# A change to a kernel

A Trainium2 kernel in Tile. Each change is traced through the code before it is run; then its result is given, and at the end why.

## The inputs

From the reference program:

~~~python
D_MODEL = 1024
BATCH = 1
SEQ = 1024
DEPTH = 1
CHUNK = 64
N_BRANCH = 4
BRANCH_W = D_MODEL // N_BRANCH
RMS_EPS = 1e-6
NEG_BIG = -1e30
LOG_FLOOR = 1e-30
HG_HEADS = 4
HG_DK = 128
HG_DV = BRANCH_W // HG_HEADS
POOL_WINDOWS = (2, 4, 8, 16)
POOL_GROUP = BRANCH_W // len(POOL_WINDOWS)
SA_HEADS = 4
SA_DH = BRANCH_W // SA_HEADS
IDX_HEADS = 8
IDX_DH = 64
TOPK_MAX = 256
Q_BLOCK = 128
N_MEM = 256
MEM_HEADS = 4
MEM_DH = BRANCH_W // MEM_HEADS
D_FF = -(-8 * D_MODEL // (3 * 256)) * 256
SPLIT_SIZES = (HG_HEADS * HG_DK, HG_HEADS * HG_DK, BRANCH_W, BRANCH_W,
               BRANCH_W,
               SA_HEADS * SA_DH, SA_DH, SA_DH,
               IDX_HEADS * IDX_DH, IDX_DH, IDX_HEADS,
               MEM_HEADS * MEM_DH)
N_IN = sum(SPLIT_SIZES)
kernel_name = "hybrid_hgrn2_pool_dsa_memxattn_block"
F32 = jnp.float32
_drawn_inputs = setup_inputs
def setup_inputs(seed: int = 0) -> dict:
    key = jax.random.key(seed)
    ks = jax.random.split(key, 18)
    L, D = DEPTH, D_MODEL
    nrm = lambda k, shape, fan: jax.random.normal(k, shape, F32) * (fan ** -0.5)
    gain = lambda k, shape: 1.0 + 0.1 * jax.random.normal(k, shape, F32)
    return {
        "x": jax.random.normal(ks[0], (BATCH, SEQ, D), F32),
        "mem": jax.random.normal(ks[1], (BATCH, N_MEM, D), F32),
        "lb_logits": jax.random.normal(ks[2], (L, HG_HEADS * HG_DK), F32),
        "w_in": nrm(ks[3], (L, D, N_IN), D),
        "w_gate": nrm(ks[4], (L, N_BRANCH, D, D), D),
        "w_branch": nrm(ks[5], (L, N_BRANCH, BRANCH_W, D), BRANCH_W),
        "w_out": nrm(ks[6], (L, D, D), D),
        "hgrn_norm": gain(ks[7], (L, BRANCH_W)),
        "pool_w": nrm(ks[8], (L, len(POOL_WINDOWS), POOL_GROUP, POOL_GROUP), POOL_GROUP),
        "pool_scale": gain(ks[9], (L, BRANCH_W)),
        "w_mem_kv": nrm(ks[10], (L, D, 2 * MEM_HEADS * MEM_DH), D),
        "norm_mem": gain(ks[11], (L, D)),
        "norm_mix_pre": gain(ks[12], (L, D)),
        "norm_mix_post": gain(ks[13], (L, D)),
        "norm_ffn_pre": gain(ks[14], (L, D)),
        "norm_ffn_post": gain(ks[15], (L, D)),
        "w_ffn_gate_up": nrm(ks[16], (L, D, 2 * D_FF), D),
        "w_ffn_down": nrm(ks[17], (L, D_FF, D), D_FF),
    }
def setup_inputs(seed=0):
    import zlib
    import numpy as np
    out = dict(_drawn_inputs(seed))
    spreads = {}
    factors = {'norm_mem': 4.606, 'hgrn_norm': 3.432, 'pool_scale': 2.802}
    for name, (base, spread) in spreads.items():
        noise = np.random.default_rng([zlib.crc32(name.encode()), seed]).standard_normal(out[name].shape)
        drawn = base * np.exp(spread * noise) if base else spread * noise
        out[name] = __import__('jax').numpy.asarray(drawn.astype(out[name].dtype))
    for name, factor in factors.items():
        out[name] = (out[name] * factor).astype(out[name].dtype)
    return out
~~~

## The kernel

This version passes the check below. Parts that the changes do not touch are left out, as marked.

~~~python
from contextlib import ExitStack
import numpy as np
import concourse.bass as bass
import concourse.tile as tile
from concourse import mybir
from concourse.masks import make_identity
from concourse._compat import with_exitstack
F32 = mybir.dt.float32
F32R = mybir.dt.float32r
U8 = mybir.dt.uint8
AF = mybir.ActivationFunctionType
OP = mybir.AluOpType
AX = mybir.AxisListType
D = 1024
T = 1024
HT = 512
NK = D // 128
CH = 64
N_IN = 3016
D_FF = 2816
EPS = 1e-6
NEG = -1e30
POOL_K = (3, 7)
DROPPED = -3e38
C_HQ, C_HF, C_HI, C_HG, C_PZ = 0, 512, 1024, 1280, 1536
C_SQ, C_SK, C_SV, C_IQ, C_IK, C_IW, C_MQ = 1792, 2048, 2112, 2176, 2688, 2752, 2760
BR_A, BR_B, BR_C, BR_M = 0, 1, 2, 3
@with_exitstack
def tile_hybrid_block(ctx, tc, x, x_t, mem_t, cols, w_in, w_gate, w_branch, w_out, hgrn_norm,
# ... lines 30 to 35 left out
    sb = ctx.enter_context(tc.tile_pool(name="sb", bufs=1))
    ps = ctx.enter_context(tc.tile_pool(name="ps", bufs=1, space=bass.MemoryType.PSUM))
    dr = ctx.enter_context(tc.tile_pool(name="dr", bufs=1, space=bass.MemoryType.DRAM))
    CLASSES = {"b16": 5, "b8": 4, "b4": 6, "t2": 3, "pj": 2}
    def st(shape, dt=F32, name=None, bufs=1, tag=None):
        return sb.tile(shape, dt, name=name, tag=tag or name, bufs=CLASSES.get(tag, bufs))
    PSUM_BUFS = {"A": 4, "B": 2, "C": 2}
    def pt(tag):
        return ps.tile([128, 512], F32, name="ps" + tag, tag="ps" + tag, bufs=PSUM_BUFS[tag])
    def f32(ap):
        return ap.bitcast(F32)
    dma = nc.sync.dma_start
    def debug(name, ap):
        if dbg is not None and name in dbg:
            dma(dbg[name], ap)
# ... lines 51 to 53 left out
    def bcast_row(src, n):
        return bass.AP(tensor=src.tensor, offset=src.offset, ap=[[0, 128], [1, n]])
    masks = st([128, 6, 32], U8, name="masks")
    def build_masks():
        for l in range(6):
            m = st([128, 128], name="mtmp", tag="t2")
# ... lines 60 to 71 left out
            for r in range(4):
                rs = slice(32 * r, 32 * r + 32)
                nc.vector.tensor_copy(masks[rs, l, :], m[rs, rs])
    biasc = st([128, 256], name="biasc")
    invc = st([128, 2, 16], name="invc")
    def build_consts():
        nc.gpsimd.memset(biasc, 0.0)
        nc.gpsimd.memset(biasc[0:64, 192:256], NEG)
        for g in range(4):
            w = 2 << g
            r0 = 64 * (g % 2)
            nc.gpsimd.memset(invc[r0:r0 + 64, g // 2, :], 1.0 / w)
            for t in range(w - 1):
                nc.gpsimd.memset(invc[r0:r0 + 64, g // 2, t:t + 1], 1.0 / (t + 1))
        for z in (hstate, zhalo, att, att32):
            nc.gpsimd.memset(z, 0.0)
# ... lines 88 to 92 left out
    poolw = st([128, 2, 2, 128], F32R, name="poolw")
    def load_small():
        dma(hgain, bcast_row(hgrn_norm, 256))
        lg = st([128, 8], name="lg")
# ... lines 97 to 113 left out
    h1d = [dr.tile([128, D], F32, name=f"h1d{i}", tag=f"h1d{i}") for i in range(8)]
    skd = st([128, 2, T], F32R, name="skd", tag="b8")
    ikh = dr.tile([128, 2, HT], F32, name="ikh", tag="ikh")
    mkd = dr.tile([128, 2, 2, 256], F32, name="mkd", tag="mkd")
    vgd = dr.tile([128, 2, 4, 256], F32, name="vgd", tag="vgd")
# ... lines 119 to 125 left out
    att32 = st([128, 4, 32], name="att32")
    def copy(o, i):
        nc.scalar.activation(o, i, AF.Copy)
    def split_ps(p, hi, lo):
        nc.scalar.activation(hi, p, AF.Copy)
        nc.vector.tensor_tensor(lo, p, f32(hi), op=OP.subtract)
    def twice_silu(o, t, p):
        nc.scalar.activation(t, p, AF.Tanh, scale=0.5)
        nc.vector.scalar_tensor_tensor(o, t, 1.0, p, op0=OP.add, op1=OP.mult)
    def pow_half(ms, w=1):
        r = st([128, 8], name="rstd", bufs=6)
        nc.gpsimd.tensor_tensor(r[:, 0:w], ms, mhalf[:, 0:w], op=OP.pow)
        return r
    def rstd_of(ss, n, w=1):
        ms = st([128, 8], name="ms", bufs=6)
        nc.vector.tensor_scalar(ms[:, 0:w], ss, 1.0 / n, EPS, op0=OP.mult, op1=OP.add)
        return pow_half(ms[:, 0:w], w)
    def mean_eps(ss):
        ms = st([128, 1], name="mse", bufs=10)
        nc.vector.tensor_scalar(ms, ss, 1.0 / D, EPS, op0=OP.mult, op1=OP.add)
        return ms
    def rstd_two(ms0, s1):
        ms = st([128, 8], name="ms", bufs=6)
        nc.vector.tensor_scalar(ms[:, 0:1], s1, 1.0 / D, ms0, op0=OP.mult, op1=OP.add)
        return pow_half(ms[:, 0:1])
    def square_sum(src, junk, name="ss"):
        ss = st([128, 1], name=name, bufs=10)
        nc.scalar.activation(junk, src, AF.Square, accum_out=ss)
        return ss
    def norm_gain(dst, src, gain, junk=None):
        ss = square_sum(src, dst if junk is None else junk)
        r = rstd_of(ss, D)
        nc.vector.scalar_tensor_tensor(dst, src, r[:, 0:1], gain, op0=OP.mult, op1=OP.mult)
    def transpose_in(xn, hi, lo, c0, tag):
        for g in range(2):
            p = pt(tag)
            pv = p.rearrange("p (a b) -> p a b", a=4)
            for a in range(4):
                k = 4 * g + a
                nc.tensor.transpose(pv[:, a, :], xn[:, k * 128:(k + 1) * 128], ident)
            split_ps(pv, hi[:, 4 * g:4 * g + 4, c0:c0 + 128], lo[:, 4 * g:4 * g + 4, c0:c0 + 128])
    side = []
    side_tag = ["A"]
    def spt():
        return pt(side_tag[0])
    def step_side():
        for e in list(side):
            for _ in range(e[1]):
                if next(e[0], "end") == "end":
                    side.remove(e)
                    break
    def start(gen, rate=1):
        e = [gen, rate]
        side.append(e)
        return e
    def need(e):
        if e in side:
            for _ in e[0]:
                pass
            side.remove(e)
    class Unit:
        def __init__(self, loads, shape, mm, evac=None, pre=None, proj=None):
            self.loads, self.shape, self.mm, self.evac = loads, shape, mm, evac
            self.pre, self.proj, self.hold, self.pieces = pre, proj, 0, 1
        def load(self):
            a, b = self.shape
            raw = st([128, 1024], name="raw", bufs=3)
            self.raw = raw[:, 0:a * b].rearrange("p (a b) -> p a b", a=a)
            for c0, c1, src in self.loads:
                dma(self.raw[:, :, c0:c1], src)
        def pload(self):
            if self.proj is not None:
                self.praw = st([128, 2, 128], name="praw", bufs=3)
                dma(self.praw, self.proj)
        def split(self):
            a, b = self.shape
            hi = st([128, 1024], F32R, name="wh", bufs=3)
            lo = st([128, 1024], F32R, name="wl", bufs=3)
            self.hi = hi[:, 0:a * b].rearrange("p (a b) -> p a b", a=a)
            self.lo = lo[:, 0:a * b].rearrange("p (a b) -> p a b", a=a)
            n = a // self.pieces
            for k in range(0, a, n):
                r = slice(k, k + n)
                eng = nc.vector if k % (2 * n) else nc.gpsimd
                nc.scalar.activation(self.hi[:, r], self.raw[:, r], AF.Copy)
                eng.tensor_tensor(self.lo[:, r], self.raw[:, r], f32(self.hi[:, r]), op=OP.subtract)
        def psplit(self):
            if self.proj is not None:
                pj = st([128, 2, 2, 128], F32R, name="pjw", tag="pj")
                self.phi, self.plo = pj[:, 0], pj[:, 1]
                nc.scalar.activation(self.phi, self.praw, AF.Copy)
                nc.gpsimd.tensor_tensor(self.plo, self.praw, f32(self.phi), op=OP.subtract)
    def kview(w, k0, nk, c0, n):
        return bass.AP(tensor=w.tensor, offset=w.offset + k0 * 128 * w.shape[1] + c0,
                       ap=[[w.shape[1], 128], [128 * w.shape[1], nk], [1, n]])
    def fm_mm(u, p, xh, xl, n=HT, whi=None, wlo=None, nk=NK, n0=0):
        whi = u.hi if whi is None else whi
        wlo = u.lo if wlo is None else wlo
        ns = slice(n0, n)
        for k in range(nk):
            nc.tensor.matmul(p[:, ns], whi[:, k, :], xh[:, k, ns], start=(k == 0), stop=False)
            nc.tensor.matmul(p[:, ns], whi[:, k, :], xl[:, k, ns], start=False, stop=False)
            nc.tensor.matmul(p[:, ns], wlo[:, k, :], xh[:, k, ns], start=False, stop=(k == nk - 1))
    def fm_unit(w, cols, evac, x_of, n=HT, pre=None, tag="B"):
        loads, o = [], 0
        for c, wd in cols:
            loads.append((o, o + wd, kview(w, 0, NK, c, wd)))
            o += wd
        def mm(u):
            u.p = pt(tag)
            fm_mm(u, u.p, *x_of(), n)
        return Unit(loads, (NK, 128), mm, evac and (lambda u: evac(u.p)), pre=pre)
    def by_token_halves(u0, u1, x_of):
        ev0, ev1 = u0.evac, u1.evac
        def mm0(u):
            u.p = pt("B")
        def mm1(u):
            u.p = pt("B")
            for n0 in (0, 256):
                for v in (u0, u1):
                    fm_mm(v, v.p, *x_of(), n0 + 256, n0=n0)
        u0.mm, u1.mm, u1.hold = mm0, mm1, 1
        u0.evac, u1.evac = None, lambda u: [ev0(u0), ev1(u1)]
    def tm_units(w, ktiles, k0, cols, xT_of, tags, evac, pre=None, defer=0):
        acc, res, waiting = [], [], []
        n = sum(wd for _, wd in cols)
        nu = ktiles // 2
        for ui in range(nu):
            loads, o = [], 0
            for c, wd in cols:
                loads.append((o, o + wd, kview(w, k0 + 2 * ui, 2, c, wd)))
                o += wd
            def mm(u, ui=ui):
                if ui == 0:
                    acc.extend(pt(t) for t in tags)
                xh, xl = xT_of()
                waiting.append((ui, u))
                if nu - defer <= ui < nu - 1:
                    return
                for t in range(4):
                    ts_ = slice(t * 128, (t + 1) * 128)
                    for vi, v in waiting:
                        for a in range(2):
                            k = 2 * vi + a
                            e = k == ktiles - 1
                            nc.tensor.matmul(acc[t][:, 0:n], xh[:, k, ts_], v.hi[:, a, :], start=(k == 0), stop=False)
                            nc.tensor.matmul(acc[t][:, 0:n], xh[:, k, ts_], v.lo[:, a, :], start=False, stop=False)
                            nc.tensor.matmul(acc[t][:, 0:n], xl[:, k, ts_], v.hi[:, a, :], start=False, stop=e)
                    if defer and ui == nu - 1:
                        evac(acc[t], t)
                waiting.clear()
            def end(u):
                for t in range(4):
                    evac(acc[t], t)
            u = Unit(loads, (2, n), mm, end if ui == nu - 1 and not defer else None, pre=pre if ui == 0 else None)
            u.hold = max(0, ui - (nu - defer)) if defer else 0
            res.append(u)
        return res
    prog = []
    def run():
        units = [e for e in prog if isinstance(e, Unit)]
        n = len(units)
        prog[0](lambda j: units[j].load())
        done = [0, 0]
        def advance(i):
            while done[0] < min(n, i + 3):
                units[done[0]].split()
                done[0] += 1
                if done[0] + 2 < n:
                    units[done[0] + 2].load()
            while done[1] < min(n, i + 2):
                units[done[1]].psplit()
                done[1] += 1
                if done[1] + 2 < n:
                    units[done[1] + 2].pload()
        i = 0
        for e in prog[1:]:
            if not isinstance(e, Unit):
                e()
                continue
            if e.pre is not None:
                e.pre()
            advance(i - e.hold)
            e.mm(e)
            step_side()
            if e.evac is not None:
                e.evac(e)
            i += 1
    S = {}
    def mem_front(load):
        mh, ml = S["memT"] = (st([128, NK, 256], F32R, name="memh", tag="b8"),
                              st([128, NK, 256], F32R, name="meml", tag="b8"))
        mt = st([128, NK, 256], name="memx", tag="b8")
        def load_mem(a, b):
            dma(mt[:, a:b], mem_t[a * 128:b * 128, :].rearrange("(k p) t -> p k t", p=128))
        dma(colt, cols)
        S["xts"] = [load_xt(0, k) for k in range(0, NK, 2)]
        load_mem(0, 4)
        load(0)
        load_mem(4, 8)
        load(1)
        load(2)
        nc.vector.memset(ones, 1.0)
        nc.vector.memset(mhalf, -0.5)
        make_identity(nc, ident)
        S["u0gen"] = uT_gen0()
        next(S["u0gen"])
        for k in range(NK):
            g = g_mem[:, k:k + 1]
            nc.scalar.activation(mh[:, k], mt[:, k], AF.Identity, scale=g)
            nc.vector.scalar_tensor_tensor(ml[:, k], mt[:, k], g, f32(mh[:, k]), op0=OP.mult, op1=OP.subtract)
        S["mt"] = mt
    def mem_rstd():
        mt = S["mt"]
        nc.scalar.activation(mt, mt, AF.Square)
        for w in (4, 2, 1):
            nc.vector.tensor_tensor(mt[:, 0:w], mt[:, 0:w], mt[:, w:2 * w], op=OP.add)
        S["mrstd"] = st([128, 256], name="mrstd", tag="t2")
        copy(S["mrstd"], rstd_rows(mt[:, 0], "C")[:, 0:256])
    def rstd_rows(acc, tag):
        n = acc.shape[-1] // 128
        p = pt(tag)
        for t in range(n):
            nc.tensor.matmul(p[:, t:t + 1], acc[:, t * 128:(t + 1) * 128], ones[:, 0:1], start=True, stop=True)
        return to_rows(rstd_of(p[:, 0:n], D, n), n, pt(tag))
    def to_rows(rs, n, p):
        for t in range(n):
            nc.tensor.matmul(p[:, t * 128:(t + 1) * 128], rs[:, t:t + 1].to_broadcast([128, 128]), ident,
                             start=True, stop=True)
        return p
    def ev_mk(c):
        def f(p):
            if c == 0:
                S["mkt"] = st([128, 2, 2, 256], F32R, name="mkt", tag="b4")
            mk = st([128, 256], name="mk", tag="t2")
            nc.vector.tensor_tensor(mk, p[:, 0:256], S["mrstd"], op=OP.mult)
            split_ps(mk, S["mkt"][:, c, 0, :], S["mkt"][:, c, 1, :])
            if c == 1:
                dma(mkd, f32(S["mkt"]))
        return f
    def ev_mv(c):
        def f(p):
            mvT = st([128, 256], name="mvT", tag="t2")
            nc.vector.tensor_tensor(mvT, p[:, 0:256], S["mrstd"], op=OP.mult)
            q = pt("C")
            for t in range(2):
                nc.tensor.transpose(q[:, t * 128:(t + 1) * 128], mvT[:, t * 128:(t + 1) * 128], ident)
            copy(mvt[:, :, c * 128:(c + 1) * 128], q[:, 0:256].rearrange("p (a b) -> p a b", a=2))
        return f
    def load_x(i):
        xt = st([128, D], name="xt", tag="b4")
        dma(xt, x[i * 128:(i + 1) * 128, :])
        return xt
    def load_xt(h, k):
        xt = st([128, 2, HT], name="xt2", tag="b4")
        dma(xt, x_t[k * 128:(k + 2) * 128, h * HT:(h + 1) * HT].rearrange("(k p) t -> p k t", p=128))
        return xt
    def uT_alloc():
        S["uT"] = (st([128, NK, HT], F32R, name="uTh", tag="b16"), st([128, NK, HT], F32R, name="uTl", tag="b16"))
    def uT_pair(xt, k, r):
        hi, lo = S["uT"]
        for a in range(2):
            u = xt[:, a]
            nc.vector.scalar_tensor_tensor(u, u, g_pre[:, k + a:k + a + 1], r, op0=OP.mult, op1=OP.mult)
            copy(hi[:, k + a], u)
            eng = nc.gpsimd if k + a in POOL_K else nc.vector
            eng.tensor_tensor(lo[:, k + a], u, f32(hi[:, k + a]), op=OP.subtract)
    def uT_gen0():
        uT_alloc()
        part = []
        for k in range(4):
            sq = st([128, 2, HT], name="xsq", tag="b4")
            acc = st([128, HT], name="xss", tag="t2")
            nc.scalar.activation(sq, S["xts"][k], AF.Square)
            eng = nc.gpsimd if k < 2 else nc.vector
            eng.tensor_tensor(acc, sq[:, 0], sq[:, 1], op=OP.add)
            part.append(acc)
            if k % 2:
                eng.tensor_tensor(part[k - 1], part[k - 1], acc, op=OP.add)
        nc.vector.tensor_tensor(part[0], part[0], part[2], op=OP.add)
        yield
        r = rstd_rows(part[0], "C")
        yield
        for k in range(0, NK, 2):
            uT_pair(S["xts"][k // 2], k, r)
            if k % 4:
                yield
    def rows1():
        rs = st([128, 4], name="xrs")
        for t in range(4):
            xt = load_x(4 + t)
            r = rstd_of(square_sum(xt, xt), D)
            nc.vector.tensor_copy(rs[:, t:t + 1], r[:, 0:1])
        yield
        copy(rrow, to_rows(rs, 4, spt()))
    def uT_gen1():
        uT_alloc()
        xts = [load_xt(1, 0)]
        for k in range(0, NK, 2):
            if k + 2 < NK:
                xts.append(load_xt(1, k + 2))
            uT_pair(xts[k // 2], k, rrow)
            yield
    def ikd_alloc(h):
        S["ikd"] = st([128, 2, T], F32R, name="ikd", tag="b8")
        if h == 1:
            dma(f32(S["ikd"][:, :, 0:HT]), ikh)
    def ev_skik(h):
        def f(p):
            ikd = S["ikd"]
            c = slice(h * HT, (h + 1) * HT)
            copy(skd[0:64, 0, c], p[0:64])
            copy(ikd[64:128, 0, c], p[64:128])
            nc.vector.tensor_tensor(skd[0:64, 1, c], p[0:64], f32(skd[0:64, 0, c]), op=OP.subtract)
            nc.vector.tensor_tensor(ikd[64:128, 1, c], p[64:128], f32(ikd[64:128, 0, c]), op=OP.subtract)
            dma(f32(skd[64:128, :, c]), f32(skd[0:64, :, c]))
            dma(f32(ikd[0:64, :, c]), f32(ikd[64:128, :, c]))
            if h == 0:
                dma(ikh, f32(ikd[:, :, 0:HT]))
        return f
    def stack_evac(p):
        q = st([128, 2, HT], F32R, name="qst", tag="b4")
        lo = st([128, HT], F32R, name="qlo", tag="t2")
        copy(q[0:64, 0, :], p[0:64])
        copy(q[64:128, 1, :], p[64:128])
        nc.vector.tensor_tensor(lo[0:64], p[0:64], f32(q[0:64, 0, :]), op=OP.subtract)
        nc.vector.tensor_tensor(lo[64:128], p[64:128], f32(q[64:128, 1, :]), op=OP.subtract)
        dma(f32(q[64:128, 0, :]), f32(lo[0:64]))
        dma(f32(q[0:64, 1, :]), f32(lo[64:128]))
        return q
    def ev_iq(h, c):
        def f(p):
            if c == 0:
                score_alloc(h)
            need(S.get(("score", h, c - 2)))
            for g in S.get(("memgen", h), []) if h == 0 else []:
                need(g)
            q = stack_evac(p)
            S["score", h, c] = start(score_gen(h, c, q), 1)
        return f
    def ev_sq(h, c):
        def f(p):
            S["sq", h, c] = stack_evac(p)
        return f
    def score_alloc(h):
        if h == 0:
            t = st([128, 896], name="sc0", tag="b4")
            S["sc", 2], S["sc", 3] = t[:, 0:384], t[:, 384:896]
        else:
            S["sc", 4] = st([128, 768], name="sc4", tag="pj")[:, 0:640]
            S["sc", 5] = st([128, 768], name="sc5", tag="pj")
            t = st([128, 1920], name="sc6", tag="b8")
            S["sc", 6], S["sc", 7] = t[:, 0:896], t[:, 896:1920]
    def score_gen(h, c, q):
        ikd = S["ikd"]
        yield
        for i in ((2, 3) if h == 0 else (4, 5, 6, 7)):
            L = (i + 1) * 128
            sc = S["sc", i]
            tc0 = (i % 4) * 128
            for o in range(0, L, 512):
                n = min(512, L - o)
                for a in range(2):
                    p = spt()
                    nc.tensor.matmul(p[:, 0:n], q[:, a, tc0:tc0 + 128], ikd[:, 0, o:o + n], start=True, stop=False)
                    nc.tensor.matmul(p[:, 0:n], q[:, a, tc0:tc0 + 128], ikd[:, 1, o:o + n], start=False, stop=True)
                    r = st([128, HT], name="relu", tag="t2")
                    nc.scalar.activation(r[:, 0:n], p[:, 0:n], AF.Relu)
                    w = iwt[:, i, 2 * c + a:2 * c + a + 1]
                    if c == 0 and a == 0:
                        nc.vector.tensor_scalar(sc[:, o:o + n], r[:, 0:n], w, None, op0=OP.mult)
                    else:
                        nc.vector.scalar_tensor_tensor(sc[:, o:o + n], r[:, 0:n], w, sc[:, o:o + n],
                                                       op0=OP.mult, op1=OP.add)
            if c == 3:
                nc.vector.memset(sc[0:64, L - 64:L], NEG)
            yield
    def topk_gen(h, budget):
        while any(("score", h, c) not in S or S["score", h, c] in side for c in range(4)):
            yield
        spent = 0.0
        for i in ((2, 3) if h == 0 else (4, 5, 6, 7)):
            sc = S["sc", i]
            L = (i + 1) * 128
            debug(f"sc{i}", sc)
            for r in range(32):
                m8 = st([128, 8], name="m8", bufs=3)
                nc.vector.max(m8, sc)
                nc.vector.match_replace(sc, m8, sc, DROPPED)
                spent += 2 * (L * 1.04e-3 + 0.07)
                if spent > budget:
                    spent -= budget
                    yield
            nc.vector.tensor_scalar(sc, sc, 0.66 * DROPPED, NEG, op0=OP.is_gt, op1=OP.mult)
            S["bias", i] = sc
    def yT_out(on, y, t):
        p = spt()
        for c in range(2):
            nc.tensor.transpose(p[:, c * 128:(c + 1) * 128], on[:, c * 128:(c + 1) * 128], ident)
        pv = p[:, 0:256].rearrange("p (a b) -> p a b", a=2)
        split_ps(pv, y[:, 0, :, t * 128:(t + 1) * 128], y[:, 1, :, t * 128:(t + 1) * 128])
    def dsa_gen(h):
        y = S["yc", h] = st([128, 2, 2, HT], F32R, name="yc", tag="b8")
        for t in range(4):
            i = 4 * h + t
            L = (i + 1) * 128
            if i >= 2:
                while ("bias", i) not in S:
                    yield
            bias = biasc[:, 256 - L:256] if i < 2 else S["bias", i]
            onacc = st([128, 4, 64], name="on", bufs=2)
            nh = 2 if L <= 512 else 1
            for h0 in range(0, 4, nh):
                P = st([128, nh, T // nh], name="P", tag="b4")
                mx = st([128, 4], name="mx", bufs=3)
                sm = st([128, 2], name="sm", bufs=3)
                for j in range(nh):
                    hd = h0 + j
                    q = S["sq", h, hd // 2][:, hd % 2, t * 128:(t + 1) * 128]
                    npc = 0
                    for o in range(0, L, 512):
                        n = min(512, L - o)
                        p = spt()
                        nc.tensor.matmul(p[:, 0:n], q, skd[:, 0, o:o + n], start=True, stop=False)
# ... lines 550 to 560 left out
                PT = st([128, 8, 128], name="PT", tag="b4")
                todo = [(j, b) for j in range(nh) for b in range(i + 1)]
                for g in range(0, len(todo), 4):
                    m = min(4, len(todo) - g)
                    p = spt()
                    for a in range(m):
                        j, b = todo[g + a]
                        nc.tensor.transpose(p[:, a * 128:(a + 1) * 128], P[:, j, b * 128:(b + 1) * 128], ident)
                    copy(PT[:, g:g + m, :], p[:, 0:m * 128].rearrange("p (a b) -> p a b", a=m))
                yield
                po = spt()
# ... lines 572 to 583 left out
    def ev_mq(h, c):
        def f(p):
            q = st([128, 2, HT], F32R, name="mqs", tag="b4")
            split_ps(p, q[:, 0, :], q[:, 1, :])
            S["mq", h, c] = q
            if c == 1:
                S["memgen", h] = [start(mem_gen(h, (0, 2)), 1), start(mem_gen(h, (1, 3), 1), 1)]
        return f
    def mem_gen(h, tiles, lag=0):
# ... lines 593 to 596 left out
        for t in tiles:
            tt = slice(t * 128, (t + 1) * 128)
            P = st([128, 4, 256], name="P", tag="b4")
            sums = st([128, 4], name="sums", bufs=3)
            mx = st([128, 8], name="mmx", bufs=2)
            for a in range(2):
# ... lines 603 to 605 left out
                for c in range(2):
                    q = S["mq", h, c]
                    nc.tensor.matmul(pv[:, c, :], q[r, 0, tt], mkt[r, c, 0, :], start=True, stop=False)
                    nc.tensor.matmul(pv[:, c, :], q[r, 0, tt], mkt[r, c, 1, :], start=False, stop=False)
# ... lines 610 to 617 left out
            PT = st([128, 8, 128], name="PT", tag="b4")
            for g in range(2):
                p = spt()
                for a in range(4):
                    hd, nb = 2 * g + a // 2, a % 2
                    nc.tensor.transpose(p[:, a * 128:(a + 1) * 128], P[:, hd, nb * 128:(nb + 1) * 128], ident)
                copy(PT[:, 4 * g:4 * g + 4, :], p.rearrange("p (a b) -> p a b", a=4))
            yield
            po = spt()
# ... lines 627 to 640 left out
        def f(p, t):
            if t == 0:
                if h == 0:
                    S["vg"] = st([128, 2, 4, 256], name="vg", tag="b8")
                    S["hg"] = S["vg"][:, 1]
                else:
                    S["hg"] = st([128, 4, 256], name="hgx", tag="b4")
            hg = S["hg"]
            sg = st([128, 256], name="hsg", tag="t2")
            twice_silu(sg, sg, p[:, 0:256])
            nc.vector.scalar_tensor_tensor(hg[:, t, :], sg, 0.5, hgain, op0=OP.mult, op1=OP.mult)
            nc.vector.tensor_scalar(iwt[:, 4 * h + t, :], p[:, 256:264], 8 ** -0.5, 0.125, op0=OP.mult, op1=OP.mult)
            if h == 1 and t == 3:
                dma(vgd[:, 1], hg)
        return f
    def ev_hi(h):
        def f(p, t):
            if t == 0:
                S["hi"] = S["vg"][:, 0] if h == 0 else st([128, 4, 256], name="hix", tag="b4")
            copy(S["hi"][:, t, :], p[:, 0:256])
            nc.vector.tensor_copy(svt[:, 4 * h + t, :], p[:, 256:320])
            if t == 3:
                if h == 1:
                    dma(vgd[:, 0], S["hi"])
                else:
                    S["v_ready", 0] = True
        return f
    def vg_reload():
        S["vg"] = st([128, 2, 4, 256], name="vg", tag="b8")
        dma(S["vg"], vgd)
        S["v_ready", 1] = True
    def ev_hf(h, hd):
        def f(p):
            need(S.get(("hgrn", h, hd - 1)))
            k, sg, fb = S["hw"][:, 0, :], S["hw"][:, 4, :], S["hw"][:, 5, :]
            nc.scalar.activation(sg, p, AF.Sigmoid)
            lb, om = lbt[:, hd, 0:1], lbt[:, hd, 1:2]
            nc.vector.tensor_scalar(k, sg, -1.0, 1.0, op0=OP.mult, op1=OP.add)
            nc.vector.tensor_scalar(k, k, om, 0.5, op0=OP.mult, op1=OP.mult)
            nc.vector.tensor_scalar(sg, sg, om, lb, op0=OP.mult, op1=OP.add)
            big = 2.0 ** 40
            nc.vector.tensor_scalar(fb, sg, big, float(np.float32(1e-30)) * big, op0=OP.mult, op1=OP.max)
            nc.vector.tensor_scalar(fb, fb, 1.0, None, op0=OP.min)
            nc.vector.tensor_scalar(sg, sg, 1.0 / big, None, op0=OP.max)
            S["hf"] = (sg, fb)
        return f
    def ev_hq(h, hd):
        def f(p):
            q, sg = S["hw"][:, 1, :], S["hw"][:, 6, :]
            twice_silu(q, sg, p)
            S["hgrn", h, hd] = start(hgrn_gen(h, hd, *S["hf"]), 1)
        return f
    def c4(ap):
        return ap.rearrange("p (a b) -> p a b", a=4)
    def hgrn_gen(h, hd, fa, fb):
# ... lines 696 to 705 left out
        def levels(ls):
            def views(i, l):
                w = 2 << l
                return [a.rearrange("p (n w) -> p n w", w=w) for a in (b, hw[:, 4 + i, :], k, q)]
            for i, l in enumerate(ls):
                H = 1 << l
# ... lines 712 to 717 left out
            for i, l in enumerate(ls):
                H = 1 << l
# ... lines 720 to 723 left out
        def gram32(todo):
            p = spt()
            pv = p.rearrange("p (l c t) -> p l c t", l=4, c=4)
            for j, (l, a, c) in enumerate(todo):
                for i in range(16):
                    s = slice(i * 32, i * 32 + 32)
                    r = 32 * (i % 4)
                    nc.tensor.matmul(pv[r:r + 32, j, i // 4, :], a[:, s], c[:, s], start=True, stop=True,
                                     tile_position=(0, r))
            for j, (l, a, c) in enumerate(todo):
                nc.vector.copy_predicated(att32, masks[:, l, None, :].to_broadcast([128, 4, 32]), pv[:, j])
        X = levels((0, 1, 2))
        yield
        gram32([(l, X[l], X[l]) for l in (0, 1, 2)] + [(5, k, q)])
        X = levels((3, 4, 5))
        yield
        gram32([(l, X[l - 3], X[l - 3]) for l in (3, 4)])
        for r in range(4):
            rs = slice(32 * r, 32 * r + 32)
            nc.vector.tensor_copy(att[rs, :, rs], att32[rs])
        p = spt()
        pv = c4(p[:, 0:128])
# ... lines 746 to 751 left out
        X = levels((6,))[0]
# ... lines 753 to 769 left out
        for c in range(4):
            nc.tensor.transpose(p[:, c * 128:(c + 1) * 128], k[:, c * 128:(c + 1) * 128], ident)
        copy(kT, p)
        yield
        while ("v_ready", h) not in S:
# ... lines 775 to 797 left out
        nc.vector.tensor_reduce(ss, sq, axis=AX.X, op=OP.add)
        r = rstd_of(ss, 64, 4)
        ov = c4(og)[:, :, 64 * (hd % 2):64 * (hd % 2) + 64]
        nc.vector.tensor_tensor(ov, pv, r[:, 0:4, None].to_broadcast([128, 4, 64]), op=OP.mult)
# ... lines 802 to 813 left out
    def ev_pz(h, c):
        def f(p):
            z = st([128, 528], name="pz", tag="b4")
            nc.gpsimd.tensor_copy(z[:, 0:16], zhalo[:, c, :])
            copy(z[:, 16:528], p)
            nc.gpsimd.tensor_copy(zhalo[:, c, :], z[:, 512:528])
            S["pool", h, c] = start(pool_gen(h, c, z), 1)
        return f
    def pool_gen(h, c, z):
# ... lines 823 to 826 left out
        def add(o, i, sh, lo, r0=0):
            nc.vector.tensor_tensor(o[r0:128, lo:528], i[r0:128, lo:528], i[r0:128, lo - sh:528 - sh], op=OP.add)
# ... lines 829 to 847 left out
        hl = st([128, 2, HT], F32R, name="phl", tag="b4")
        copy(hl[:, 0, :], z[:, 16:528])
        nc.vector.tensor_tensor(hl[:, 1, :], z[:, 16:528], f32(hl[:, 0, :]), op=OP.subtract)
        yield
# ... lines 852 to 856 left out
        nc.vector.tensor_scalar(ys, p, pscale[:, c:c + 1], None, op0=OP.mult)
        copy(y[:, 0, c, :], ys)
        nc.vector.tensor_tensor(y[:, 1, c, :], ys, f32(y[:, 0, c, :]), op=OP.subtract)
        if c == 1:
            debug(f"yb{h}", f32(y).rearrange("p a b c -> p (a b c)"))
    def gate_units(h, br, ykey, fs, first=False, last=False, pre=None):
        res = []
        for f in fs:
            def mm(u):
                u.p, u.q = pt("B"), pt("C")
                fm_mm(u, u.p, *S["uT"])
                y = S[ykey, h]
                fm_mm(u, u.q, y[:, 0], y[:, 1], whi=u.phi, wlo=u.plo, nk=2)
# ... lines 870 to 890 left out
    def stag(tag):
        def f():
            side_tag[0] = tag
        return f
    def wout_units(h):
        res = []
        for ch in range(2):
            def evac(p, t, ch=ch):
                cs = slice(ch * 512, (ch + 1) * 512)
                if ch == 0 and t == 0:
                    side_tag[0] = "A"
                    S["wo"] = st([128, 4, D], name="wo", tag="b16")
                    g = S["gains"] = st([128, 2, D], name="gains", tag="b8")
                    dma(g[:, 0, :], bcast_row(norm_mix_post, D))
                    dma(g[:, 1, :], bcast_row(norm_ffn_pre, D))
                ss = square_sum(p, st([128, HT], name="wjunk", tag="t2"), name="wss")
                S["wss", t, ch] = ss if ch else mean_eps(ss)
                nc.vector.tensor_tensor(S["wo"][:, t, cs], p, S["gains"][:, 0, cs], op=OP.mult)
                if ch == 1:
                    h1_tile(h, t)
            res += tm_units(w_out, NK, 0, [(ch * 512, 512)], lambda: S["mT"], "BBCC" if ch else "AAAA", evac,
                            pre=stag("A" if ch else "C"), defer=2 * ch)
        return res
    def h1_tile(h, t):
        if t == 0:
            S["h1x"] = {0: load_x(4 * h)}
        if t < 3:
            S["h1x"][t + 1] = load_x(4 * h + t + 1)
        wo = S["wo"][:, t, :]
        r = rstd_two(S["wss", t, 0], S["wss", t, 1])
        un = S["un", t] = st([128, D], name="un", tag="b4")
        nc.vector.scalar_tensor_tensor(wo, wo, r[:, 0:1], S["h1x"][t], op0=OP.mult, op1=OP.add)
        dma(h1d[4 * h + t], wo)
        norm_gain(un, wo, S["gains"][:, 1, :])
    def u2_gen(h, tag):
        S["u2T"] = (st([128, NK, HT], F32R, name="u2h", tag="b16"), st([128, NK, HT], F32R, name="u2l", tag="b16"))
        for t in range(4):
            transpose_in(S["un", t], S["u2T"][0], S["u2T"][1], t * 128, tag)
            yield
    def ffn_units(h, groups, late):
        res = []
        f0 = 0
        for gi, n in enumerate(groups):
            last = gi == len(groups) - 1
            def ev_g(j, fp):
                def f(p):
                    if fp == 0 and j == 0:
                        S["hT"] = (st([128, 8, HT], F32R, name="hTh", tag="b16"),
                                   st([128, 8, HT], F32R, name="hTl", tag="b16"))
                    sg = S["silu", j] = st([128, HT], name="silu", tag="t2")
                    twice_silu(sg, sg, p)
                return f
            def ev_u(j, fp):
                def f(p):
                    sg = S["silu", j]
                    nc.vector.scalar_tensor_tensor(sg, sg, 0.5, p, op0=OP.mult, op1=OP.mult)
                    hh, hl = S["hT"][0][:, fp + j, :], S["hT"][1][:, fp + j, :]
                    copy(hh, sg)
                    nc.gpsimd.tensor_tensor(hl, sg, f32(hh), op=OP.subtract)
                return f
            for fp in range(n):
                c = (f0 + fp) * 128
                res.append(fm_unit(w_fgu, [(c, 128)], ev_g(0, fp), lambda: S["u2T"]))
                res.append(fm_unit(w_fgu, [(D_FF + c, 128)], ev_u(0, fp), lambda: S["u2T"]))
                if h == 1 and gi == 0 and fp == 0:
                    by_token_halves(res[0], res[1], lambda: S["u2T"])
            if last:
                res.append(late)
            for ch in range(2):
                def evac(p, t, ch=ch, gi=gi, last=last):
                    side_tag[0] = "A"
                    if gi == 0 and ch == 0 and t == 0:
                        S["acc"] = st([128, 4, D], name="acc", tag="b16")
                    cs = slice(ch * 512, (ch + 1) * 512)
                    o = S["acc"][:, t, cs]
                    if gi == 0:
                        copy(o, p)
                    else:
                        nc.vector.tensor_tensor(o, p, o, op=OP.add)
                    if last:
                        if ch == 0 and t == 0:
                            S["fgain"] = st([128, D], name="fgain", tag="b4")
                            dma(S["fgain"], bcast_row(norm_ffn_post, D))
                        ss = square_sum(o, st([128, HT], name="wjunk", tag="t2"), name="wss")
                        S["fss", t, ch] = ss if ch else mean_eps(ss)
                        if ch == 0:
                            nc.vector.tensor_tensor(o, o, S["fgain"][:, cs], op=OP.mult)
                        else:
                            g = st([128, HT], name="og", tag="t2")
                            nc.vector.tensor_tensor(g, o, S["fgain"][:, cs], op=OP.mult)
                            final_tile(h, t, g)
                res += tm_units(w_fd, n, f0, [(ch * 512, 512)], lambda: S["hT"], "BBCC" if ch else "AAAA", evac,
                                pre=stag("A" if ch else "C"), defer=3 if last and ch == 1 and h == 1 else 0)
            f0 += n
        return res
    def final_tile(h, t, g):
        i = 4 * h + t
        if t == 0:
            S["fh"] = {}
        for j in range(t, min(t + 2, 4)):
            if j not in S["fh"]:
                S["fh"][j] = st([128, D], name="ht", tag="b4")
                dma(S["fh"][j], h1d[4 * h + j])
        a = S["acc"][:, t, :]
        r = rstd_two(S["fss", t, 0], S["fss", t, 1])
        for c in range(2):
            cs = slice(c * 512, (c + 1) * 512)
            nc.vector.scalar_tensor_tensor(a[:, cs], g if c else a[:, cs], r[:, 0:1], S["fh"][t][:, cs], op0=OP.mult, op1=OP.add)
            dma(out[i * 128:(i + 1) * 128, cs], a[:, cs])
    def all_of(gen):
        for _ in gen:
            pass
    def XT():
        return S["uT"]
    def wu(c, evac, pre=None):
        return fm_unit(w_in, [(c, 128)], evac, XT, pre=pre)
    def skik(h):
        return fm_unit(w_in, [(C_SK, 64), (C_IK, 64)], ev_skik(h), XT)
    def head(h, hd):
        return [wu(C_HF + 128 * hd, ev_hf(h, hd)), wu(C_HQ + 128 * hd, ev_hq(h, hd))]
    def thg(h):
        return tm_units(w_in, NK, 0, [(C_HG, 256), (C_IW, 8)], XT, "AAAA", ev_hg(h), pre=stag("C")) + [stag("A")]
    def thi(h):
        return tm_units(w_in, NK, 0, [(C_HI, 256), (C_SV, 64)], XT, "AAAA", ev_hi(h), pre=stag("C")) + [stag("A")]
    def iq(h):
        return [wu(C_IQ + 128 * c, ev_iq(h, c)) for c in range(4)]
    def two(c0, ev, h):
        return [wu(c0 + 128 * c, ev(h, c)) for c in range(2)]
    def mix_alloc(h):
        ymb = st([128, 2, 2, 2, HT], F32R, name="ymb", tag="b16")
        S["ym", h], S["yb", h] = ymb[:, 0], ymb[:, 1]
        S["hw"] = st([128, 8, HT], name="hw", tag="b16")
    def needs(*keys):
        def f():
            for k in keys:
                e = S[k]
                for g in (e if isinstance(e[0], list) else [e]):
                    need(g)
        return f
    def begin0(load):
        mem_front(load)
        S["u0"] = start(S["u0gen"], 1)
    prog.append(begin0)
    kv_units = [fm_unit(w_mem_kv, [(c * 128, 128)], None, lambda: S["memT"], n=256, tag="A") for c in range(4)]
    for i, u in enumerate(kv_units):
        u.pieces = 1 if i else 4
    def kv_out():
        mem_rstd()
        for c in range(4):
            (ev_mk(c) if c < 2 else ev_mv(c - 2))(kv_units[c].p)
    prog += kv_units + [lambda: need(S["u0"]), load_small, build_consts, build_masks]
    prog.append(lambda: [mix_alloc(0), ikd_alloc(0)])
    mq = two(C_MQ, ev_mq, 0)
    prog += [mq[0], kv_out, mq[1]] + [lambda: start(rows1())] + thg(0) + [skik(0)] + head(0, 0) + iq(0)
    def go_topk(h, budget):
        def f():
            S["topk", h] = start(topk_gen(h, budget), 1)
        return f
    def go_dsa(h, rate):
        def f():
            S["dsa", h] = start(dsa_gen(h), rate)
        return f
    prog += [go_topk(0, 2.2)] + two(C_PZ, ev_pz, 0) + thi(0)
    prog += two(C_SQ, ev_sq, 0) + [go_dsa(0, 1)] + head(0, 1)
    prog += [needs(("memgen", 0))] + gate_units(0, BR_M, "ym", range(8), first=True)
    prog += head(0, 2) + [needs(("pool", 0, 0), ("pool", 0, 1))] + gate_units(0, BR_B, "yb", range(8))
    prog += head(0, 3) + [needs(("topk", 0), ("dsa", 0))] + gate_units(0, BR_C, "yc", range(8))
    prog += [needs(*(("hgrn", 0, i) for i in range(4)))] + gate_units(0, BR_A, "ya", range(8), last=True)
    def start_u1():
        S["u1"] = start(uT_gen1(), 1)
    prog += [start_u1] + wout_units(0)
    def front1():
        need(S["u1"])
        ikd_alloc(1)
        S["u2", 0] = start(u2_gen(0, "C"), 1)
    prog += [front1] + thg(1) + [needs(("u2", 0))] + [skik(1)] + iq(1) + [go_topk(1, 4.2)] + thi(1) + two(C_SQ, ev_sq, 1)
    def late0():
        S["u1b"] = start(uT_gen1(), 1)
    prog += [go_dsa(1, 1)] + ffn_units(0, (8, 8, 6), late0)
    def rest1():
        need(S["u1b"])
        need(S["topk", 1])
        need(S["dsa", 1])
        mix_alloc(1)
        vg_reload()
        S["mkt"] = st([128, 2, 2, 256], F32R, name="mkt", tag="b4")
        dma(f32(S["mkt"]), mkd)
    prog += [rest1] + head(1, 0) + two(C_MQ, ev_mq, 1) + gate_units(1, BR_C, "yc", range(5), first=True)
    prog += head(1, 1) + gate_units(1, BR_C, "yc", range(5, 8), first=True) + two(C_PZ, ev_pz, 1)
    prog += [needs(("memgen", 1))] + gate_units(1, BR_M, "ym", range(2)) + head(1, 2)
    prog += gate_units(1, BR_M, "ym", range(2, 8)) + [needs(("pool", 1, 0), ("pool", 1, 1))] + gate_units(1, BR_B, "yb", range(1))
    prog += head(1, 3) + gate_units(1, BR_B, "yb", range(1, 8))
    prog += [needs(*(("hgrn", 1, i) for i in range(4)))] + gate_units(1, BR_A, "ya", range(8), last=True)
    prog += wout_units(1)
    prog += [lambda: all_of(u2_gen(1, "A"))] + ffn_units(1, (8, 8, 6), lambda: None)
    run()
_INS = ['x', 'x_t', 'mem_t', 'cols', 'w_in', 'w_gate', 'w_branch', 'w_out', 'hgrn_norm', 'pool_w', 'w_mem_kv',
        'norm_mix_post', 'norm_ffn_pre', 'norm_ffn_post', 'w_ffn_gate_up', 'w_ffn_down']
_OUTS = [((1, 1024, 1024), 'float32')]
def lay_out(inputs):
    a = {k: np.asarray(v) for k, v in inputs.items()}
    a["x_t"], a["mem_t"] = a["x"][0].T, a["mem"][0].T
    a["cols"] = np.concatenate([a[k][0].reshape(-1, 128).T
                                for k in ("norm_mem", "norm_mix_pre", "pool_scale", "lb_logits")], axis=1)
    return {k: np.ascontiguousarray(a[k]) for k in _INS}
def kernel(**inputs):
    import concourse.bacc as _bacc
    from concourse.bass_utils import run_bass_kernel_spmd as _run
    nc = _bacc.Bacc("TRN2", target_bir_lowering=False, num_devices=1)
    arrays, args = {}, []
    for name, a in lay_out(inputs).items():
        arrays[f"in_{name}_dram"] = a
        args.append(nc.dram_tensor(f"in_{name}_dram", a.shape, mybir.dt.from_np(a.dtype), kind="ExternalInput").ap())
    for i, (shape, dtype) in enumerate(_OUTS):
        dt = mybir.dt.from_np(np.dtype(dtype))
        args.append(nc.dram_tensor(f"out_{i}_dram", shape, dt, kind="ExternalOutput").ap())
    with tile.TileContext(nc) as tc:
        tile_hybrid_block(tc, *args)
    r = _run(nc, [arrays], core_ids=[0])
    return r.results[0]["out_0_dram"]
~~~

## The check

Each version is built for the chip and then run in the instruction-level simulator with its race detector on. The run must end, and the outputs must be finite and agree with the reference within bounds. A version can fail by a data race, a semaphore race, a deadlock, NaN or inf, wrong values, a read of memory that it has not written, or a refusal by the build. The simulator fills memory that was never written with NaN and refuses most reads of bytes that still belong to an earlier tile. Tile gives a tile its slot at its first write; tiles of one tag take their slots in the order in which the code first writes them, while other ready work may be reordered; a deadlock over slots is found when the kernel is built. The race detector takes semaphore waits and drains, with what follows from them, as order. Queue order serves between TensorE's matmuls and transposes, except in the row-tile case below; on another engine it does not order a compute instruction's write after an earlier compute instruction's read, whatever the distance. It also counts as data races, when nothing orders them, two engines on one PSUM bank and 32-partition quadrant, reads included; two matmuls from different row tiles of one tiling mode into one bank and quadrant; and two Pool instructions in which different Q7 cores both read or both write the same 16 partitions, the cores being counted from each operand's start partition. A wait on an engine's compute instruction covers its earlier compute instructions. Most reads of SBUF or PSUM bytes last written under another tensor's name are refused, padding included.

## Change 1, to the kernel above

~~~diff
--- before.py
+++ after.py
@@ -330,6 +330,7 @@
         make_identity(nc, ident)
         S["u0gen"] = uT_gen0()
         next(S["u0gen"])
+        next(S["u0gen"])
         for k in range(NK):
             g = g_mem[:, k:k + 1]
             nc.scalar.activation(mh[:, k], mt[:, k], AF.Identity, scale=g)
@@ -341,13 +342,13 @@
         for w in (4, 2, 1):
             nc.vector.tensor_tensor(mt[:, 0:w], mt[:, 0:w], mt[:, w:2 * w], op=OP.add)
         S["mrstd"] = st([128, 256], name="mrstd", tag="t2")
-        copy(S["mrstd"], rstd_rows(mt[:, 0], "C")[:, 0:256])
-    def rstd_rows(acc, tag):
+        copy(S["mrstd"], to_rows(rstd_cols(mt[:, 0], "C"), 2, pt("C"))[:, 0:256])
+    def rstd_cols(acc, tag):
         n = acc.shape[-1] // 128
         p = pt(tag)
         for t in range(n):
             nc.tensor.matmul(p[:, t:t + 1], acc[:, t * 128:(t + 1) * 128], ones[:, 0:1], start=True, stop=True)
-        return to_rows(rstd_of(p[:, 0:n], D, n), n, pt(tag))
+        return rstd_of(p[:, 0:n], D, n)
     def to_rows(rs, n, p):
         for t in range(n):
             nc.tensor.matmul(p[:, t * 128:(t + 1) * 128], rs[:, t:t + 1].to_broadcast([128, 128]), ident,
@@ -404,8 +405,9 @@
                 eng.tensor_tensor(part[k - 1], part[k - 1], acc, op=OP.add)
         nc.vector.tensor_tensor(part[0], part[0], part[2], op=OP.add)
         yield
-        r = rstd_rows(part[0], "C")
-        yield
+        rs = rstd_cols(part[0], "C")
+        yield
+        r = to_rows(rs, 4, pt("C"))
         for k in range(0, NK, 2):
             uT_pair(S["xts"][k // 2], k, r)
             if k % 4:
@@ -1033,15 +1035,15 @@
     prog.append(begin0)
     kv_units = [fm_unit(w_mem_kv, [(c * 128, 128)], None, lambda: S["memT"], n=256, tag="A") for c in range(4)]
     for i, u in enumerate(kv_units):
-        u.pieces = 1 if i else 4
+        u.pieces = 2 if i else 4
     def kv_out():
         mem_rstd()
         for c in range(4):
             (ev_mk(c) if c < 2 else ev_mv(c - 2))(kv_units[c].p)
-    prog += kv_units + [lambda: need(S["u0"]), load_small, build_consts, build_masks]
+    prog += kv_units + [lambda: need(S["u0"])]
     prog.append(lambda: [mix_alloc(0), ikd_alloc(0)])
     mq = two(C_MQ, ev_mq, 0)
-    prog += [mq[0], kv_out, mq[1]] + [lambda: start(rows1())] + thg(0) + [skik(0)] + head(0, 0) + iq(0)
+    prog += [mq[0], kv_out, mq[1]] + [lambda: start(rows1())] + [load_small] + thg(0) + [build_consts, build_masks, skik(0)] + head(0, 0) + iq(0)
     def go_topk(h, budget):
         def f():
             S["topk", h] = start(topk_gen(h, budget), 1)
~~~

### Trace

1. Hunks, in diff order.
 - `mem_front`: a second `next(S["u0gen"])`. Touches psC, `ms`, `rstd`, `ones`, `mhalf`.
 - `mem_rstd`, `rstd_rows`: split into `rstd_cols` (matmuls, then `rstd_of`) plus an explicit `to_rows(..., 2, pt("C"))`.
 - `uT_gen0`: `rstd_cols` before the second yield, `to_rows(rs, 4, pt("C"))` after it.
 - `kv_units`: `pieces` goes from 1 to 2 for units 1 to 3. Touches `wh`, `wl` (3 slots each).
 - `prog`: `load_small` moves to just before `thg(0)`. `build_consts` and `build_masks` move to just after it. Touches `hgain`, `lg`, `poolw`, `masks`, `biasc`, `invc`, `hstate`, `zhalo`, `att`, `att32`, and tag t2 through `mtmp`.

2. Second `next`. The first call runs the squares and adds, ending at the yield after `part[0] += part[2]`. The second runs `rstd_cols(part[0], "C")`, whose matmuls read `ones[:, 0:1]` and whose `pow_half` reads `mhalf[:, 0:w]`. Are both written by then? `nc.vector.memset(ones, 1.0)` and `nc.vector.memset(mhalf, -0.5)` stand above both calls, so the reads have producers under the same names. `ident` is first needed in `to_rows`, and `make_identity` is also above. This closes.

3. Values of `rstd_cols`. For `part[0]` the width is 512, so n = 4. Four matmuls each write one column of p, each with start and stop true. Does a later start spoil an earlier column? The Trainium skill's PSUM page says that a starting matmul clears only status bits, not data, and none of these columns accumulates again. `rstd_of(p[:, 0:n], D, n)` then forms [128,4] on VectorE from PSUM, and the pow runs on GpSimd from the SBUF tile `ms`, so no Pool operand lies in PSUM. The result is the whole [128,8] `rstd` tile, with columns 0 to 3 written. `to_rows(rs, 4, ...)` reads columns 0 to 3 only. In `mem_rstd` the accumulator is `mt[:, 0]`, width 256, n = 2. `to_rows` gets 2 and writes columns 0 to 255, and the copy reads `[:, 0:256]`. No unwritten column is read.

4. Slots across the new yield. Does `rs` survive until its use? `rstd` has 6 slots. Between its creation and the step of unit 0, `mem_front` only does the `mh`/`ml` work, which takes no `rstd` or `ms`. The psC tile of the columns dies at the `tensor_scalar` in `rstd_of`. The row tile takes a psC slot at its first write in unit 0's step, and psC has 2. The t2 slots: acc0, acc1, acc2 take three, and acc3 takes acc1's slot, since `part[0] += acc1` has been issued. `part[0]` then has its last reader earlier than before.

5. Trips of `u0gen` in `run`. Unit 0's `step_side`: `to_rows`, `uT_pair` for k = 0 and k = 2, yield. Unit 1's: k = 4 and k = 6, yield. Unit 2's: end, `side.remove`. `need(S["u0"])` then finds nothing in `side` and returns. All eight k slices of uTh/uTl are emitted before mq[0], their first reader. `r` stays a psC tile read by VectorE, with `u` in SBUF as the other tensor input, so only one input comes from PSUM. Its last read comes before `mem_rstd` asks for psC. The kv units hold all four psA banks until `kv_out`; does anything ask for psA meanwhile? The generator names "C" and mq[0] uses "B", so no slot cycle forms.

6. `mem_rstd` on psC. The column tile dies in `rstd_of` and the row tile dies at the copy into `mrstd`. `ev_mv` for c = 0 and 1 each take one psC and release it at `copy(mvt...)`. Two slots suffice.

7. Pieces. a = 8, pieces 2, n = 4. k = 0: `k % 8` is 0, GpSimd. k = 4: VectorE. The slices 0:4 and 4:8 cover all eight k tiles, and each subtract reads the `hi` slice that the activation just above wrote. Unit 3 is the first to reuse slot 0, with two engines writing `wl` in halves. Could the VectorE half start before unit 0's matmuls have read the old tile? Tile tracks each access and holds the new tile's writers behind the release of the old tile, which depends on all of its accessors. All operands are in SBUF at start partition 0, so the VectorE quadrant hang condition is not met. The Pool instruction covers all 128 partitions, as its neighbours do, so the same cores serve the same partitions.

8. `load_small` moved. What was emitted after its old place and is now ahead of it? `mix_alloc`, `ikd_alloc`, mq[0], `kv_out`, mq[1], `start(rows1())`. mq reads uT. `ev_mq` only does `split_ps`. `kv_out` reads `mt`, `ones`, `mhalf`, `ident`, `mrstd`. Calling `start` runs no generator body. None of these reads `hgain`, `lbt` or `poolw`. The first reader of `hgain` is `ev_hg` in the last unit of `thg(0)`, after `load_small`. `lbt` is read in `ev_hf(0,0)`, later still. `g_mem` and `g_pre` come from `colt`, loaded in `mem_front`. Part of `load_small` is left out, so its temporaries cannot be counted. Printed holders of b4 at that point are `mkt` and two `mqs`, 3 of 6. psA is free after `kv_out`.

9. `build_consts` moved. Printed writes: `biasc`, `invc`, `hstate`, `zhalo`, `att`, `att32`. Could a side generator running in `thg(0)` read one? `rows1` and the two `mem_gen` run there. `rows1` reads x, writes `xrs`, and writes `rrow`. The printed part of `mem_gen` reads `mkt`, the mq tiles, P and `ident`. Its left-out lines are not judged, and no printed line ties them to these constants. Named readers come later: `att`/`att32` in `hgrn_gen`, started in `ev_hq(0,0)` after skik(0); `zhalo` in `ev_pz`; `biasc` in `dsa_gen`. Does the late memset destroy live data? `zhalo` is first updated in `ev_pz`, and `att32` in `gram32`. Both come after.
 Pool cores: the full `biasc` memset and the one on 0:64 both start at 0. Each `invc` group uses one start (0 or 64) for both of its memsets. Within `biasc` and within `invc`, the same core rewrites each partition.

10. `build_masks` moved. The `mtmp` tiles take t2 after `hsg`. Which t2 tiles outlive this point? `mrstd` ended with `ev_mv(1)`, and each `hsg` ends in its own evacuation. The qlo and relu tiles start with `iq(0)`, later. Each `mtmp`'s last printed read is the copy into `masks`. Three slots cannot all be held by tiles with later readers, so no cycle follows. The first printed `masks` reader is `gram32`, inside `hgrn_gen`, after the new position. Lines 60 to 71 are left out.

11. Unit order and prefetch. The list of `Unit` objects is unchanged and only callables moved, so the raw/wh/wl rotation and `hold` stay as they were. `thg(0)` still ends with `stag("A")`, now before `build_consts`; the printed part of that code takes no psum tile. `rows1` calls `to_rows(rs, 4, spt())` with the side tag set to "C" inside `thg(0)`, and no other printed psC tile is held for long there.
 A leftover call to `rstd_rows` would be a Python error. The printed callers were the two changed ones, and no printed line names it any more.

12. Weighing. Arithmetic is the same in another order, slots rotate without a new holder, and every moved initialiser still precedes its printed readers. The riskiest new access is the read of `hgain` in `ev_hg(0)` soon after the moved load, closed by `[load_small] + thg(0)`, with `masks`/`att32` next, closed by `build_masks` and `build_consts` preceding `head(0, 0)`. The remaining doubt lies in the left-out lines. The forecast is that the version passes.

Verdict before the run: it passes the check (chance of passing: 91 in 100).

### Result

The version passed the check.

## Why change 1 passed

A near version read memory that it had not written, or went out of bounds:

~~~text
RuntimeError: Attempt to read data for sbuf tensor hgain_71 (id: 14) accessed memory that's uninitialized
~~~

From that version to this one:

~~~diff
--- before.py
+++ after.py
@@ -1044,5 +1044,5 @@
     prog.append(lambda: [mix_alloc(0), ikd_alloc(0)])
     mq = two(C_MQ, ev_mq, 0)
-    prog += [mq[0], kv_out, mq[1]] + [lambda: start(rows1())] + thg(0) + [load_small, build_consts, build_masks, skik(0)] + head(0, 0) + iq(0)
+    prog += [mq[0], kv_out, mq[1]] + [lambda: start(rows1())] + [load_small] + thg(0) + [build_consts, build_masks, skik(0)] + head(0, 0) + iq(0)
     def go_topk(h, budget):
         def f():
~~~

The easiest break lies in moving initialisers among the units that read them. `thg(0)` contains a reader: its fourth unit calls `ev_hg`, which runs `nc.vector.scalar_tensor_tensor(hg[:, t, :], sg, 0.5, hgain, op0=OP.mult, op1=OP.mult)`.

The bytes of `hgain` come from `dma(hgain, bcast_row(hgrn_norm, 256))` in `load_small`. In this version `[load_small] + thg(0)` issues that DMA before the four units, so Tile sees a write before the read and can make the read wait.

The near version had `thg(0) + [load_small, build_consts, build_masks, skik(0)]`. There the evacuation was emitted with no earlier write of `hgain`. The message names `hgain_71` and uninitialized memory. It does not name the instruction; the `ev_hg` multiply is the likely reader, being the only printed one between the two positions.

The deciding rule comes from the message and the stated check: a VectorE read of SBUF memory that was never written is refused. A write emitted later cannot supply an earlier read.

`build_consts` and `build_masks` may stay after `thg(0)`. Their printed readers, such as `copy_predicated(att32, masks[...], ...)` in `gram32`, start only with `head(0, 0)`. In the split norm, `rs` comes from `rstd_cols` before the yield, and `to_rows(rs, 4, pt("C"))` follows it.

The trace in hindsight. The forecast was right. Step 8 decided it: it places the first reader of `hgain` in `ev_hg`, in the last unit of `thg(0)`, after `load_small`.

The same step has one false statement: "`ev_mq` only does `split_ps`". For c = 1 it also starts two `mem_gen` generators through `S["memgen", h] = [start(mem_gen(h, (0, 2)), 1), start(mem_gen(h, (1, 3), 1), 1)]`. Step 9 does count them, and the conclusion on `hgain` stands.

Steps 8, 9 and 10 leave parts of `load_small`, `mem_gen` and `build_masks` open. The pass settles for the simulator that no unwritten read, detected race or slot deadlock hides there, and that the Pool memsets and the two-piece `wl` split draw no race report. None of this has been run on a chip.

To carry over. When an initialiser is moved past a group of units, expand the group and find the first evacuation that reads each tile it fills: here `ev_hg` inside `thg(0)` needs `hgain`, so `load_small` must come before that group, while the masks may come after it.
